# A change to a kernel

A Trainium2 kernel in raw Bass. Each change is traced through the code before it is run; then its result is given, and at the end why.

## The inputs

From the reference program:

~~~python
D_MODEL = 2048
BATCH = 1
SEQ = 512
DEPTH = 1
GRID_W = 64
CTX_LEN = 256
HEAD_DIM = 128
A_Q_HEADS = 6
A_KV_HEADS = 2
B_Q_HEADS = 6
B_KV_HEADS = 2
CONV_CH = D_MODEL - (A_Q_HEADS + B_Q_HEADS) * HEAD_DIM
CONV_WIDTH = 3
WINDOW = 128
Q_BLOCK = 128
ROPE_BASE = 10000.0
ROPE_PAIRS = HEAD_DIM // 4
NORM_EPS = 1e-6
NEG_INF = -1e30
ATTN_SCALE = HEAD_DIM ** -0.5
FFN_HIDDEN = ((8 * D_MODEL + 3 * 256 - 1) // (3 * 256)) * 256
KV_W_A = A_KV_HEADS * HEAD_DIM
KV_W_B = B_KV_HEADS * HEAD_DIM
OFF_AK = 0
OFF_AV = OFF_AK + KV_W_A
OFF_BK = OFF_AV + KV_W_A
OFF_BV = OFF_BK + KV_W_B
KV_COLS = OFF_BV + KV_W_B
OFF_AQ = KV_COLS
OFF_BQ = OFF_AQ + A_Q_HEADS * HEAD_DIM
OFF_CONV = OFF_BQ + B_Q_HEADS * HEAD_DIM
IN_COLS = OFF_CONV + 3 * CONV_CH
N_MOD = 6
kernel_name = "hybrid_parallel_groups_dit_block"
_drawn_inputs = setup_inputs
def setup_inputs(seed: int = 0) -> dict:
    key = jax.random.key(seed)
    ks = jax.random.split(key, 20)
    f32 = jnp.float32
    D, F, L = D_MODEL, FFN_HIDDEN, DEPTH
    def nrm(k, shape, scale):
        return jax.random.normal(k, shape, f32) * scale
    return {
        "x": nrm(ks[0], (BATCH, SEQ, D), 1.0),
        "c": nrm(ks[1], (BATCH, D), 1.0),
        "ctx": nrm(ks[2], (BATCH, CTX_LEN, D), 1.0),
        "c_ctx": nrm(ks[3], (D,), 1.0),
        "w_ada": nrm(ks[4], (L, D, N_MOD * D), D ** -0.5),
        "b_ada": nrm(ks[5], (L, N_MOD * D), 0.01),
        "g_mix_pre": 1.0 + nrm(ks[6], (L, D), 0.02),
        "g_mix_post": 1.0 + nrm(ks[7], (L, D), 0.02),
        "g_ffn_pre": 1.0 + nrm(ks[8], (L, D), 0.02),
        "g_ffn_post": 1.0 + nrm(ks[9], (L, D), 0.02),
        "w_in": nrm(ks[10], (L, D, IN_COLS), D ** -0.5),
        "q_norm": 1.0 + nrm(ks[11], (L, HEAD_DIM), 0.02),
        "k_norm": 1.0 + nrm(ks[12], (L, HEAD_DIM), 0.02),
        "sink": nrm(ks[13], (L, B_Q_HEADS), 1.0),
        "conv_w": nrm(ks[14], (L, CONV_WIDTH, CONV_CH), CONV_WIDTH ** -0.5),
        "w_out": nrm(ks[15], (L, D, D), D ** -0.5),
        "w_gate": nrm(ks[16], (L, D, F), D ** -0.5),
        "w_up": nrm(ks[17], (L, D, F), D ** -0.5),
        "w_down": nrm(ks[18], (L, F, D), F ** -0.5),
    }
def setup_inputs(seed=0):
    import zlib
    import numpy as np
    out = dict(_drawn_inputs(seed))
    spreads = {}
    factors = {'b_ada': 3.278,
     'g_mix_pre': 3.392,
     'g_mix_post': 4.75,
     'g_ffn_pre': 4.723,
     'g_ffn_post': 58.927,
     'q_norm': 35.022,
     'k_norm': 102.883,
     'sink': 8.0}
    for name, (base, spread) in spreads.items():
        noise = np.random.default_rng([zlib.crc32(name.encode()), seed]).standard_normal(out[name].shape)
        drawn = base * np.exp(spread * noise) if base else spread * noise
        out[name] = __import__('jax').numpy.asarray(drawn.astype(out[name].dtype))
    for name, factor in factors.items():
        out[name] = (out[name] * factor).astype(out[name].dtype)
    return out
~~~

## The kernel

This version passes the check below. Parts that the changes do not touch are left out, as marked.

~~~python
from contextlib import ExitStack
import concourse.bass as bass
from concourse import mybir
ALU = mybir.AluOpType
ACT = mybir.ActivationFunctionType
AX = mybir.AxisListType
F32 = mybir.dt.float32
F32R = mybir.dt.float32r
P = 128
D = 2048
KC = D // P
SEQ = 512
CTX = 256
TOK = SEQ + CTX
NQB = SEQ // P
HEADS = 12
A_HEADS = 6
GROUP = 3
# ... lines 19 to 21 left out
SCALE = float(P) ** -0.5
UCOLS = 256
UCH = 4
UNIT = UCH * UCOLS
RING = 4
# ... lines 27 to 30 left out
IN_JOBS = KV_JOBS + CONV_JOBS + Q_JOBS
# ... lines 32 to 34 left out
U_IN = ADA0_UNITS
U_OUT = U_IN + 4 * IN_JOBS
# ... lines 37 to 41 left out
ADA_ITEM = 4
LAG = 2
OUT_ORDER = (0, 3, 1, 2)
BASE = 16512
R_H = BASE
R_C = R_H + 65536
R_QKV = R_C + 32768
# ... lines 49 to 53 left out
def slot_in(u):
    v = u - U_IN
    return v % 2, ADA0_UNITS // 4 + v // 2 + 1
# ... lines 57 to 66 left out
def key_window(i):
    h, n = divmod(i, NQB)
    if h < A_HEADS:
        return 0, SEQ
    lo, hi = max(n - 1, 0), min(n + 2, NQB)
    return P * lo, P * (hi - lo)
def hybrid_block(nc, a, out):
# ... lines 74 to 76 left out
    def sem(name):
        return ctx.enter_context(nc.semaphore(name))
    with ctx:
        PS = ctx.enter_context(nc.psum_tensor("PS", [P, 8, 512], F32))
        psf = PS[:, :, :].rearrange("p b n -> p (b n)")
# ... lines 82 to 84 left out
        hhi = sb("hhi", [P, KC, SEQ], R_H, F32R)
# ... lines 86 to 91 left out
        qraw = sb("qraw", [P, 2, SEQ], R_C)
        qsq = sb("qsq", [P, 2, SEQ], R_C + 4096)
        qsw = sb("qsw", [P, 2, SEQ], R_C + 8192)
        gpre = sb("gpre", [P, 4, SEQ], R_C + 12288)
        gpost = sb("gpost", [P, 4, SEQ], R_C)
        zpad = sb("zpad", [P, 4, SEQ + 2], R_C + 20480)
        pt = sb("pt", [P, 2, 6, SEQ], R_C)
        prob = [sb(f"prob{n}", [P, TOK], R_C + 24576 + 3072 * n) for n in range(2)]
        ytok = sb("ytok", [P, NQB, D], R_C)
        xT = sb("xT", [P, KC, TOK], R_QKV)
        qT = sb("qT", [P, HEADS, SEQ], R_QKV)
        kT = sb("kT", [P, 4, TOK], R_QKV + 24576)
        vv = sb("vv", [P, 6, 512], R_QKV + 36864)
        ktmp = sb("ktmp", [P, 8, TOK], R_QKV)
        xtok2 = sb("xtok2", [P, NQB, D], R_QKV)
        grow = sb("grow", [P, D], R_QKV + 32768)
        h2t = sb("h2t", [P, 3, SEQ], R_QKV + 32768)
        diag = sb("diag", [P, KC, P], R_QKV + 40960)
        facc = sb("facc", [P, KC, SEQ], R_QKV)
# ... lines 111 to 119 left out
        def small(name, shape, dt=F32):
            n = 4
            for s in shape[1:]:
                n *= s
            t = sb(name, shape, at[0], dt)
            at[0] += (n + 31) // 32 * 32
            return t
        ident = small("ident", [P, P])
        ones = small("ones", [P, P])
        prob.append(sb("prob2", [P, TOK], at[0]))
        cosT = small("cosT", [P, SEQ])
        sinT = small("sinT", [P, SEQ])
        maskl = small("maskl", [P, P])
        maskr = small("maskr", [P, P])
        colA = small("colA", [P, 128])
        colB = small("colB", [P, 80])
        sil = small("sil", [P, 32])
        silp = small("silp", [P, 64 + 124], F32R)
        msum = small("msum", [P, 32, 4])
        modc = small("modc", [P, 96])
        modx = small("modx", [P, 32])
        gain = small("gain", [P, 5, KC])
        xss = small("xss", [P, 4, 6])
        qss = small("qss", [P, 4, 24])
        yss = small("yss", [P, NQB, OUT_JOBS])
        tss = small("tss", [P, 3, 4, NQB])
        ysq = small("ysq", [P, UCOLS])
        sinkc = small("sinkc", [P, A_HEADS])
        mx = small("mx", [P, 48])
        nb = small("nb", [P, 48])
        rsum = small("rsum", [P, 48])
        rinv = small("rinv", [P, 48])
        esink = small("esink", [P, 48])
# ... lines 153 to 181 left out
        unit_used = sem("unit_used")
# ... lines 183 to 185 left out
        x_turned = sem("x_turned")
        x_kept = sem("x_kept")
        row_kept = sem("row_kept")
        row_turned = sem("row_turned")
        mods = sem("mods")
        h_t = sem("h_t")
        h_hi = sem("h_hi")
        h_lo = sem("h_lo")
        ada_used = sem("ada_used")
        ada_sum = sem("ada_sum")
        mod_add = sem("mod_add")
        bank_act = sem("bank_act")
        bank_dve = sem("bank_dve")
        ksq = sem("ksq")
        kstat = sem("kstat")
        kswap = sem("kswap")
        kdone = sem("kdone")
        qswap = sem("qswap")
        qsq_made = sem("qsq_made")
        qsum = sem("qsum")
        qdone = sem("qdone")
        zdone = sem("zdone")
        conv_y = sem("conv_y")
        dchain = sem("dchain")
        s_done = sem("s_done")
        nb_done = sem("nb_done")
        p_done = sem("p_done")
# ... lines 213 to 220 stand in the diff
        g_diag = sem("g_diag")
        g_row = sem("g_row")
        g_kept = sem("g_kept")
        y_sq = sem("y_sq")
        y_gated = sem("y_gated")
        x1_done = sem("x1_done")
        x1_sq = sem("x1_sq")
# ... lines 228 to 250 left out
        def _(sp):
            def w_load(slot, src):
                sp.dma_start(stage[:, slot, :].rearrange("p (k n) -> p k n", k=UCH), src).then_inc(stage_in[slot], 16)
            for b in range(4):
                for k in range(KC):
# ... lines 256 to 272 left out
            with sp.Fori(0, OUT_JOBS) as j:
                for q in range(4):
                    k = UCH * OUT_ORDER[q]
                    src = v_out[:, k:k + UCH, bass.ds(j * UCOLS, UCOLS)]
                    sp.wait_ge(lo_ready, U_OUT - 1 + q + 4 * j)
# ... lines 278 to 297 left out
            sp.wait_ge(stored, 16 * NQB)
        @block.gpsimd
        def _(pool):
# ... lines 301 to 312 left out
            pool.wait_ge(x1_done, NQB)
            nc.gpsimd.memset(facc[:, :, :].rearrange("p c n -> p (c n)"), 0.0).then_inc(facc_zero, 1)
        @block.scalar
        def _(act):
            def copy_(dst, src):
                return nc.scalar.activation(dst, src, ACT.Copy)
            def split_hi(u, slot, count):
                act.wait_ge(stage_in[slot], 16 * count)
                act.wait_ge(unit_used, u - RING + 1)
                copy_(whi[:, u % RING, :], stage[:, slot, :]).then_inc(hi_ready, 1)
            def sqrt_(use, dst, src):
                act.wait_ge(rms, RSQRT_STEPS * use + 1)
                nc.scalar.activation(dst, src, ACT.Sqrt).then_inc(rms, 1)
            ld = lambda dst, src: act.dma_start(dst, src).then_inc(const_in, 16)
# ... lines 327 to 343 left out
            for t in range(6):
                src = a["x"][P * t:P * t + P, :] if t < 4 else a["ctx"][P * (t - 4):P * (t - 4) + P, :]
                act.dma_start(xtok[:, t, :], src).then_inc(x_in[t], 16)
            act.dma_start(maskl[:], a["mask_left"]).then_inc(mask_in, 16)
            act.dma_start(maskr[:], a["mask_right"]).then_inc(mask_in, 16)
            act.wait_ge(cols_ready, 1)
            nc.scalar.activation(sil[:], cA, ACT.Silu).then_inc(silu_ready, 1)
            def keep_row(b):
                act.wait_ge(unit_used, 16 * b + 16)
                if b:
                    act.wait_ge(row_turned, b)
                copy_(row4[:, :], psf[0:4, 1024 * (b % 2):1024 * (b % 2) + 1024]).then_inc(row_kept, 1)
            def keep_x(g):
                t, c = g // 4, g % 4
                act.wait_ge(x_turned, g + 1)
                copy_(xT[:, 4 * c:4 * c + 4, P * t:P * t + P],
                      PS[:, 4 + g % 2, :].rearrange("p (c n) -> p c n", c=4)).then_inc(x_kept, 1)
            for u in range(ADA0_UNITS):
                act.wait_ge(stage_in[u % RING], 16 * (u // RING + 1))
                if u >= RING:
                    act.wait_ge(unit_used, u - RING + 1)
                copy_(whi[:, u % RING, :], stage[:, u % RING, :]).then_inc(hi_ready, 1)
# ... lines 366 to 379 left out
            for u in range(U_IN, U_IN + 4):
                split_hi(u, *slot_in(u))
            act.wait_ge(x_turned, 24)
            for j in range(KC):
                act.wait_ge(h_t, 2 * j + 1)
                copy_(hhi[:, j, :], xT[:, j, 0:SEQ]).then_inc(h_hi, 1)
                act.wait_ge(h_t, 2 * j + 2)
# ... lines 387 to 394 stand in the diff
                    act.wait_ge(kdone, 2)
                else:
                    act.wait_ge(h_lo, 2 * KC)
                copy_(ktmp[:, 0, 0:SEQ], PS[:, 0, :]).then_inc(bank_act, 1)
                copy_(ktmp[:, 0:2, SEQ:TOK], PS[:, 2, :].rearrange("p (s n) -> p s n", s=2)).then_inc(bank_act, 1)
                act.wait_ge(bank_act, 4 * b + 2)
                swap(ktmp[:, 7, 0:SEQ], ktmp[:, 0, 0:SEQ], kswap)
# ... lines 402 to 405 left out
            def k_swap_second(b):
                act.wait_ge(bank_dve, 2 * b + 1)
                act.wait_ge(kdone, 2 * b + 1)
                swap(ktmp[:, 7, 0:SEQ], ktmp[:, 1, 0:SEQ], kswap)
            def v_job(b):
                act.wait_ge(unit_used, U_IN + 8 * b + 8)
                for t in (0, 4):
                    copy_(vv[:, t:t + 2, UCOLS * b:UCOLS * b + UCOLS],
                          PS[:, 3 + t // 2, :].rearrange("p (t n) -> p t n", t=2)).then_inc(bank_act, 1)
            def conv_job(j):
                act.wait_ge(unit_used, U_C + 4 * j + 4)
                if j == 4:
                    act.wait_ge(zdone, 2)
                for s in range(2):
                    c = 2 * (j % 2) + s
                    dst = (gpre[:, c, :], gpost[:, c, :], zpad[:, c, 1:SEQ + 1])[j // 2]
                    copy_(dst, PS[:, 2 * (j % 3) + s, :]).then_inc(bank_act, 1)
            def q_job(j):
                act.wait_ge(unit_used, U_Q + 4 * j + 4)
                if j == 0:
                    act.wait_ge(kdone, 4)
                    act.wait_ge(conv_y, 4)
                else:
                    act.wait_ge(qdone, 2 * j)
# ... lines 430 to 437 stand in the diff
                    for s in range(2):
                        nc.scalar.activation(qsq[:, s, :], qraw[:, s, :], ACT.Square).then_inc(qsq_made, 1)
            for u in range(U_IN + 4, U_OUT + 4):
                e = u - 3
                if e == U_IN + 4:
                    k_job(0)
                if e == U_IN + 6:
# ... lines 445 to 455 left out
                    v_job(1)
                if e > U_C and (e - U_C) % 4 == 0:
                    j = (e - U_C) // 4 - 1
                    if j < CONV_JOBS:
                        conv_job(j)
                    else:
# ... lines 462 to 472 stand in the diff
                lo, w = key_window(i)
                act.wait_ge(nb_done, i + 1)
                if i == 2:
                    act.wait_ge(qdone, HEADS)
                if i >= 3:
                    act.wait_ge(pt_turned, i - 2)
                sc = qss[:, 3, i:i + 1] if h < A_HEADS else SCALE
                nc.scalar.activation(prob[i % 3][:, 512 - w:TOK], psf[:, s0 + 512 - w:s0 + TOK], ACT.Exp,
                                     bias=nb[:, i:i + 1], scale=sc, accum_out=rsum[:, i:i + 1]).then_inc(p_done, 1)
                if h >= A_HEADS:
                    nc.scalar.activation(esink[:, i:i + 1], sinkc[:, h - A_HEADS:h - A_HEADS + 1], ACT.Exp,
                                         bias=nb[:, i:i + 1]).then_inc(es_done, 1)
            def keep_pt(i):
                h, n = divmod(i, NQB)
                lo, w = key_window(i)
                act.wait_ge(pt_turned, i + 1)
                if i == NQB:
# ... lines 490 to 497 stand in the diff
            for i in range(4 * HEADS + LAG):
                if i < 4 * HEADS:
# ... lines 500 to 507 stand in the diff
            def y_squares(j):
                for t in range(NQB):
                    act.wait_ge(bank_dve, 4 + 2 * j + t // 2 + 1)
                    if j or t:
                        act.wait_ge(y_sq, NQB * j + t)
                    nc.scalar.activation(ysq[:], ytok[:, t, UCOLS * j:UCOLS * j + UCOLS], ACT.Square,
                                         accum_out=yss[:, t, j:j + 1]).then_inc(y_sq, 1)
            def keep_gate_row(c):
                act.wait_ge(g_row, c + 1)
                copy_(grow[:, 512 * c:512 * c + 512], PS[:, 6 + c % 2, :]).then_inc(g_kept, 1)
            for u in range(U_OUT + 4, U_FFN + 4):
                e = u - 3
                if u < U_FFN:
                    split_hi(u, *slot_in(u))
                else:
                    act.wait_ge(stage_in[u - U_FFN], 16 * (ffn_fills(u - U_FFN) + 1))
                    act.wait_ge(unit_used, e)
                    copy_(whi[:, u % RING, :], stage[:, u - U_FFN, :]).then_inc(hi_ready, 1)
                if e in (U_OUT + 3, U_OUT + 4):
                    keep_gate_row(2 * (e - U_OUT - 3))
                    keep_gate_row(2 * (e - U_OUT - 3) + 1)
                if (e - U_OUT) % 4 == 0:
                    y_squares((e - U_OUT) // 4 - 1)
            sqrt_(4, tss[:, 0, 2, :], tss[:, 0, 1, :])
            for t in range(NQB):
# ... lines 533 to 538 left out
            for j in range(KC):
# ... lines 540 to 545 left out
                copy_(hhi[:, j, :], h2t[:, j % 3, :]).then_inc(h2_hi, 1)
            def squares(d):
                act.wait_ge(unit_used, U_END - 8)
# ... lines 549 to 556 left out
            def keep_f(c):
                act.wait_ge(f_turned, c + 1)
                for t in range(2):
                    copy_(facc_tok[:, c, t, :], PS[:, 4 + t, :]).then_inc(f_kept_act, 1)
            def ffn(g, last):
                for r in range(GROUP_UNITS):
                    def silu(half):
                        act.wait_ge(unit_used, U_FFN + 1 + r + GROUP_UNITS * g)
# ... lines 565 to 567 left out
                    def upper(half):
                        for s in range(2):
                            act.wait_ge(hid_done, 4 * g + 2 * half + s + 1)
                            copy_(hidhi[:, 2 * half + s, :], sg[:, s, :]).then_inc(hid_hi, 1)
# ... lines 572 to 575 left out
                    if last and r >= 16:
# ... lines 577 to 579 left out
                    if not (last and r >= GROUP_UNITS - RING):
                        act.wait_ge(stage_in[r % RING], 16 * (ffn_fills(r % RING) + r // RING + 2) + 96 * g)
                        act.wait_ge(unit_used, U_FFN + 1 + r + GROUP_UNITS * g)
                        copy_(whi[:, r % RING, :], stage[:, r % RING, :]).then_inc(hi_ready, 1)
            with act.Fori(0, GROUPS - 1) as g:
                ffn(g, False)
            ffn(GROUPS - 1, True)
            sqrt_(6, tss[:, 2, 2, :], tss[:, 2, 1, :])
# ... lines 588 to 597 stand in the diff
                                        ALU.subtract).then_inc(lo_ready, 1)
            def rsqrt_head(use, dst, sums, n):
                nc.vector.tensor_scalar(dst, sums, 1.0 / n, EPS, ALU.mult, ALU.add).then_inc(rms, 1)
            def rsqrt_tail(use, mean, root, tmp):
                n = RSQRT_STEPS * use + 2
                steps = (
                    lambda: nc.vector.reciprocal(root, root),
                    lambda: nc.vector.tensor_tensor(tmp, root, root, ALU.mult),
                    lambda: nc.vector.tensor_tensor(tmp, tmp, mean, ALU.mult),
                    lambda: nc.vector.tensor_scalar(tmp, tmp, -0.5, 1.5, ALU.mult, ALU.add),
# ... lines 608 to 626 left out
            for u in range(ADA0_UNITS):
                split_lo(u, u % RING)
# ... lines 629 to 642 left out
            nc.vector.tensor_tensor(modc[:, 0:32], msum[:, :, 0], bA[:, 0:32], ALU.add).then_inc(mods, 1)
            nc.vector.tensor_tensor(modx[:, :], msum[:, :, 1], bA[:, 0:32], ALU.add).then_inc(mods, 1)
# ... lines 645 to 651 left out
            def h_full(j):
                nc.vector.tensor_scalar(xT[:, j, 0:SEQ], xT[:, j, 0:SEQ], gain[:, 0, j:j + 1], modc[:, j:j + 1],
                                        ALU.mult, ALU.add).then_inc(h_t, 1)
                nc.vector.tensor_scalar(xT[:, j, SEQ:TOK], xT[:, j, SEQ:TOK], gain[:, 1, j:j + 1],
                                        modx[:, j:j + 1], ALU.mult, ALU.add).then_inc(h_t, 1)
# ... lines 657 to 670 left out
            def ada_step():
# ... lines 672 to 682 left out
                else:
                    nc.vector.scalar_tensor_tensor(acc[:], w, sil[:, k:k + 1], acc[:], ALU.mult, ALU.add)\
                        .then_inc(ada_used, 1)
            def mod_block(b, sums=PS[:, 6, 0:8]):
                dve.wait_ge(ada_sum, b + 1)
                nc.vector.tensor_tensor(modc[:, 32 + 8 * b:40 + 8 * b], sums,
                                        bA[:, 32 + 8 * b:40 + 8 * b], ALU.add).then_inc(mod_add, 1)
            def k_job(b):
                dve.wait_ge(unit_used, U_IN + 8 * b + 4)
                nc.vector.tensor_copy(ktmp[:, 1, 0:SEQ], PS[:, 1, :]).then_inc(bank_dve, 1)
            def k_mean(s):
                dve.wait_ge(kstat, s + 1)
                rsqrt_head(1 + s, ktmp[:, 4, :], psf[:, 3072:3072 + TOK], P)
            def k_finish(b, s):
                raw, part, res = ktmp[:, s, :], ktmp[:, 7, 0:SEQ], kT[:, 2 * b + s, :]
                dve.wait_ge(bank_dve, 2 * b + 1)
                dve.wait_ge(bank_act, 4 * b + 2)
                if b == 0:
# ... lines 701 to 703 left out
                    link(nc.vector.scalar_tensor_tensor(part, part, kgs, sinT[:], ALU.mult, ALU.mult))
                    link(nc.vector.scalar_tensor_tensor(t[:, 0:SEQ], raw[:, 0:SEQ], kg, cosT[:], ALU.mult, ALU.mult))
                    link(nc.vector.tensor_scalar(t[:, SEQ:TOK], raw[:, SEQ:TOK], kg, None, ALU.mult))
                    link(nc.vector.tensor_tensor(t[:, 0:SEQ], t[:, 0:SEQ], part, ALU.add))
                    nc.vector.tensor_tensor(res, t, ktmp[:, 5, :], ALU.mult).then_inc(kdone, 1)
                else:
                    dve.wait_ge(kswap, 64 * (s + 3))
                    link(nc.vector.tensor_tensor(part, part, sinT[:], ALU.mult))
                    link(nc.vector.tensor_tensor(res[:, 0:SEQ], raw[:, 0:SEQ], cosT[:], ALU.mult))
                    link(nc.vector.tensor_copy(res[:, SEQ:TOK], raw[:, SEQ:TOK]))
                    nc.vector.tensor_tensor(res[:, 0:SEQ], res[:, 0:SEQ], part, ALU.add).then_inc(kdone, 1)
            def v_job(b):
                dve.wait_ge(unit_used, U_IN + 8 * b + 8)
                nc.vector.tensor_copy(vv[:, 2:4, UCOLS * b:UCOLS * b + UCOLS],
                                      PS[:, 4, :].rearrange("p (t n) -> p t n", t=2)).then_inc(bank_dve, 1)
            def q_finish(j, heads=(0, 1)):
# ... lines 720 to 726 stand in the diff
                        link(nc.vector.scalar_tensor_tensor(res, raw, qg, cosT[:], ALU.mult, ALU.mult))
                    else:
                        link(nc.vector.tensor_tensor(part, part, sinT[:], ALU.mult))
                        link(nc.vector.tensor_tensor(res, raw, cosT[:], ALU.mult))
                    nc.vector.tensor_tensor(res, res, part, ALU.add).then_inc(qdone, 1)
            def z_job(j):
                for s in range(2):
# ... lines 734 to 736 left out
                    nc.vector.tensor_tensor(z, z, gpre[:, c, :], ALU.mult).then_inc(zdone, 1)
            def conv(c):
                dve.wait_ge(zdone, 3 + c)
                y = gpre[:, c, :]
                link(nc.vector.tensor_scalar(y, zpad[:, c, 0:SEQ], tap(0, c), None, ALU.mult))
                link(nc.vector.scalar_tensor_tensor(y, zpad[:, c, 1:SEQ + 1], tap(1, c), y, ALU.mult, ALU.add))
                link(nc.vector.scalar_tensor_tensor(y, zpad[:, c, 2:SEQ + 2], tap(2, c), y, ALU.mult, ALU.add))
                nc.vector.tensor_tensor(y, y, gpost[:, c, :], ALU.mult).then_inc(conv_y, 1)
            for u in range(U_IN + 4, U_OUT + 4):
# ... lines 746 to 765 left out
                if e == U_C:
                    dve.wait_ge(unit_used, U_C)
# ... lines 768 to 771 left out
                if e == U_Q + 15:
                    dve.wait_ge(qsum, 3)
                    rsqrt_head(3, qss[:, 0, :], PS[:, 7, 0:24], P)
                if e == U_Q + 18:
                    rsqrt_tail(3, qss[:, 0, :], qss[:, 1, :], qss[:, 2, :])
                    link(nc.vector.tensor_scalar(qss[:, 3, :], qss[:, 1, :], SCALE, None, ALU.mult))
# ... lines 778 to 783 left out
                if e == U_C + 24:
                    z_job(5)
                if e == U_C + 25:
                    conv(2)
                if e == U_C + 26:
                    conv(3)
                for _ in range(ada_steps(u)):
# ... lines 791 to 836 stand in the diff
                    .then_inc(o_lo, 1)
            def keep_conv_lo(c):
                dve.wait_ge(o_hi, c + 1)
# ... lines 840 to 864 stand in the diff
                nc.vector.tensor_tensor(gain[:, 2, :], modc[:, 32:48], g_mix_post, ALU.mult).then_inc(mods, 1)
                dve.wait_ge(mods, 5)
                for k in range(KC):
                    ins = nc.vector.tensor_scalar(diag[:, k, :], ident[:], gain[:, 2, k:k + 1], None, ALU.mult)
                    if k % 4 == 3:
                        ins.then_inc(g_diag, 1)
            def y_job(j):
                dve.wait_ge(unit_used, U_OUT + 4 * j + 4)
# ... lines 873 to 876 left out
            def y_gate(j):
                dve.wait_ge(y_sq, NQB * j + NQB)
                dve.wait_ge(g_kept, j // 2 + 1)
                y = ytok[:, :, UCOLS * j:UCOLS * j + UCOLS]
                g = grow[:, UCOLS * j:UCOLS * j + UCOLS].unsqueeze(1).broadcast_to([P, NQB, UCOLS])
                nc.vector.tensor_tensor(y, y, g, ALU.mult).then_inc(y_gated, 1)
            gate_diag()
            for u in range(U_OUT + 4, U_FFN + 4):
                e = u - 3
                if (e - U_OUT) % 4 == 0:
                    y_job((e - U_OUT) // 4 - 1)
                if (e - U_OUT) % 4 == 2 and e > U_OUT + 4:
                    y_gate((e - U_OUT) // 4 - 1)
                for _ in range(ada_steps(u)):
                    ada_step()
                if u == U_OUT + 29:
                    mod_block(7)
                split_lo(u, slot_in(u)[0] if u < U_FFN else u - U_FFN)
            dve.wait_ge(mod_add, 8)
            nc.vector.scalar_tensor_tensor(gain[:, 3, :], modc[:, 64:80], 1.0, g_ffn_pre, ALU.add, ALU.mult)\
# ... lines 897 to 903 left out
            dve.wait_ge(x2_in, 16 * NQB)
            for t in range(NQB):
                nc.vector.scalar_tensor_tensor(ytok[:, t, :], ytok[:, t, :], tss[:, 0, 2, t:t + 1], xtok2[:, t, :],
                                               ALU.mult, ALU.add).then_inc(x1_done, 1)
            dve.wait_ge(x1_sq, NQB)
# ... lines 909 to 932 left out
            def ffn(g, last):
                for r in range(GROUP_UNITS):
                    if r in (7, 15):
                        half = r // 8
                        dve.wait_ge(unit_used, U_FFN + 1 + r + GROUP_UNITS * g)
# ... lines 938 to 946 left out
                    if r >= 16:
                        d = r - 16
                        dve.wait_ge(unit_used, U_FFN + 1 + r + GROUP_UNITS * g)
# ... lines 950 to 971 left out
            for t in range(NQB):
                r1 = tss[:, 2, 2, t:t + 1]
                x1 = ytok[:, t, :]
                nc.vector.scalar_tensor_tensor(otok[:, t, 0:1536].rearrange("p (c n) -> p c n", c=3),
                                               facc_tok[:, 0:3, t, :], r1,
                                               x1[:, 0:1536].rearrange("p (c n) -> p c n", c=3),
                                               ALU.mult, ALU.add).then_inc(o_made, 1)
                nc.vector.scalar_tensor_tensor(otok[:, t, 1536:D], PS[:, 4 + t, :], r1, x1[:, 1536:D],
                                               ALU.mult, ALU.add).then_inc(o_made, 1)
        @block.tensor
        def _(pe):
            mm = nc.tensor.matmul
# ... lines 984 to 995 left out
            def turn_rows(b):
                pe.wait_ge(row_kept, b + 1)
                for q in range(8):
                    n = 4 * (8 * b + q)
                    last = nc.tensor.transpose(PS[:, 6, n:n + 4], row4[:, P * q:P * q + P], ident[0:4, 0:4])
                last.then_inc(row_turned, 1)
            pe.wait_ge(silp_ready, 2)
            for u in range(ADA0_UNITS):
# ... lines 1004 to 1008 left out
                for s in range(2):
                    mm(PS[:, 2 * (b % 2) + s, :], c4, whi[:, u % RING, 512 * s:512 * s + 512],
                       start=(k == 0), stop=False)
                    last = mm(PS[:, 2 * (b % 2) + s, :], c4, wlo[:, u % RING, 512 * s:512 * s + 512],
                              start=False, stop=(k == KC - 1))
                last.then_inc(unit_used, 1)
                if 24 <= u < 48:
# ... lines 1016 to 1020 left out
                    for i in range(4):
                        n = P * (4 * c + i)
                        last = nc.tensor.transpose(PS[:, 4 + g % 2, P * i:P * i + P], xtok[:, t, n:n + P], ident[:])
                    last.then_inc(x_turned, 1)
# ... lines 1025 to 1027 left out
            def ada_reduce(b, bank=6, col=0):
                pe.wait_ge(ada_used, 16 * b + 16)
                pe.wait_ge(mod_add, b)
                for q in range(8):
                    last = mm(PS[:, bank, col + q:col + q + 1], acc[:, P * q:P * q + P], ones[:, 0:1], start=True, stop=True)
                last.then_inc(ada_sum, 1)
            def k_units(b, first):
                for q in range(4):
                    u = U_IN + 8 * b + q
                    pe.wait_ge(lo_ready, u + 1)
                    for i in range(UCH):
# ... lines 1039 to 1041 left out
                        for s in range(2):
                            w = wt(u % RING, i, s)
                            three(PS[:, s, :], w, (hhi[:, k, :], hlo[:, k, :]), k == 0, k == KC - 1)
                            last = three(PS[:, 2, CTX * s:CTX * s + CTX], w, (chi[:, k, :], clo[:, k, :]),
                                         (k, s) == (0, 0), (k, s) == (KC - 1, 1))
                    last.then_inc(unit_used, 1)
            def k_sum(s):
# ... lines 1049 to 1052 left out
                mm(PS[:, 7, 0:CTX], ones[:], ktmp[:, 2 + s, SEQ:TOK], start=True, stop=True).then_inc(kstat, 1)
            def v_units(b):
                for q in range(4):
                    u = U_IN + 8 * b + 4 + q
                    pe.wait_ge(lo_ready, u + 1)
                    for i in range(UCH):
# ... lines 1059 to 1061 left out
                        for t in range(6):
# ... lines 1063 to 1066 left out
                            last = three(PS[:, 3 + t // 2, UCOLS * (t % 2):UCOLS * (t % 2) + UCOLS], x, w,
                                         k == 0 and t % 2 == 0, k == KC - 1 and t % 2 == 1)
                    last.then_inc(unit_used, 1)
# ... lines 1070 to 1084 left out
            def product(banks, slot, q, first, last_, x=(hhi, hlo), chunk_ready=None):
                for i in range(UCH):
# ... lines 1087 to 1089 left out
                    for s in range(2):
                        last = three(PS[:, banks + s, :], wt(slot, i, s), (x[0][:, k, :], x[1][:, k, :]),
                                     first and i == 0, last_ and i == UCH - 1)
                return last
            def q_sum(j):
                pe.wait_ge(qsq_made, 2 * j + 2)
                for s in range(2):
                    for n in range(NQB):
                        c = NQB * (2 * j + s) + n
                        last = mm(PS[:, 7, c:c + 1], qsq[:, s, P * n:P * n + P], ones[:, 0:1], start=True, stop=True)
                last.then_inc(qsum, 1)
            def q_units(i3, sums):
                for r in range(3):
                    pe.wait_ge(bank_act, 4 + 2 * r + 6 * i3)
                    for q in range(4):
                        n = 4 * r + q
                        pe.wait_ge(lo_ready, U_C + 1 + n + 12 * i3)
                        product(2 * r, n % RING, q, q == 0, q == 3).then_inc(unit_used, 1)
# ... lines 1108 to 1117 left out
            def scores(i):
                h, n = divmod(i, NQB)
                kv = h // GROUP
                lo, w = key_window(i)
                if n == 0:
                    pe.wait_ge(qdone, h + 1)
                if i >= 2:
                    pe.wait_ge(p_done, i - 1)
                s0 = 1024 * (i % 2)
                qb = qT[:, h, P * n:P * n + P]
                mm(psf[:, s0 + 512 - w:s0 + 512], qb, kT[:, kv, lo:lo + w], start=True, stop=True)
                mm(psf[:, s0 + 512:s0 + TOK], qb, kT[:, kv, SEQ:TOK], start=True, stop=True).then_inc(s_done, 1)
            def turn(i):
# ... lines 1131 to 1138 stand in the diff
                    ada_reduce(5, 5, CTX)
                if i == ADA_ITEM + KC - LAG + 1:
                    pe.wait_ge(mod_add, 6)
                for k in range(w // P):
                    s = 512 - w + P * k
                    nc.tensor.transpose(psf[:, 2048 + lo + P * k:2048 + lo + P * k + P], prob[i % 3][:, s:s + P], ident[:])
# ... lines 1145 to 1166 stand in the diff
                    k = k0 + i
                    w = (whi[:, q, UCOLS * i:UCOLS * i + UCOLS], wlo[:, q, UCOLS * i:UCOLS * i + UCOLS])
                    for t in range(NQB):
                        o = (hhi[:, k, P * t:P * t + P], hlo[:, k, P * t:P * t + P])
                        last = three(PS[:, banks + t // 2, UCOLS * (t % 2):UCOLS * (t % 2) + UCOLS], o, w,
                                     (q, i, t % 2) == (0, 0, 0), (q, i, t % 2) == (3, UCH - 1, 1))
                last.then_inc(unit_used, 1)
            def first_out_unit(q, chunks):
                pe.wait_ge(lo_ready, U_OUT + 1 + q)
                pe.wait_ge(o_lo, chunks)
                out_unit(0, q)
            def gate_row(c):
                pe.wait_ge(g_diag, c + 1)
                if c >= 2:
                    pe.wait_ge(g_kept, c - 1)
                for i in range(4):
                    last = mm(PS[:, 6 + c % 2, P * i:P * i + P], ones[:], diag[:, 4 * c + i, :], start=True, stop=True)
                last.then_inc(g_row, 1)
# ... lines 1185 to 1199 stand in the diff
            first_out_unit(3, 4 + HEADS)
# ... lines 1201 to 1208 stand in the diff
                        pe.wait_ge(bank_dve, 4 + 2 + 6 * i3)
                    for q in range(4):
                        pe.wait_ge(lo_ready, U_OUT + 5 + 4 * r + q + 12 * i3)
                        out_unit(2 * ((r + 1) % 3), q)
                    if r == 2:
                        ada_reduce(6 + i3)
            for q in range(4):
                pe.wait_ge(lo_ready, U_FFN - 3 + q)
                out_unit(2, q)
            def turn_x1(j):
                if j >= 2:
                    pe.wait_ge(h2_t, j - 1)
                for t in range(NQB):
                    last = mm(PS[:, 4 + j % 2, P * t:P * t + P], ytok[:, t, P * j:P * j + P], diag[:, t, :],
                              start=True, stop=True)
                last.then_inc(h2_turned, 1)
            def h2_chunk(j):
                if j + 2 < KC:
                    turn_x1(j + 2)
                pe.wait_ge(h2_lo, j + 1)
            pe.wait_ge(x1_diag, NQB)
            turn_x1(0)
            turn_x1(1)
            def turn_f(c):
# ... lines 1233 to 1236 left out
                for t in range(NQB):
                    for i in range(4):
                        last = nc.tensor.transpose(PS[:, 4 + t, P * i:P * i + P],
                                                   facc[:, 4 * c + i, P * t:P * t + P], ident[:])
                last.then_inc(f_turned, 1)
            def ffn(g, first=False, last=False):
                r = 0
                for job in range(4):
# ... lines 1245 to 1251 left out
                    for q in range(4):
                        pe.wait_ge(lo_ready, U_FFN + 1 + r + GROUP_UNITS * g)
                        product(2 * (job % 2), r % RING, q, q == 0, q == 3, (hhi, hlo),
                                h2_chunk if first and job == 0 else None).then_inc(unit_used, 1)
                        r += 1
                for d in range(8):
# ... lines 1258 to 1262 left out
                    product(2 * (d % 2), r % RING, 0, True, True, (hidhi, hidlo),
                            (lambda i: pe.wait_ge(hid_lo, 1 + i + 4 * g)) if d == 0 else None).then_inc(unit_used, 1)
# ... lines 1265 to 1273 left out
            pe.wait_ge(f_sqsum, KC)
            for t in range(NQB):
                last = mm(PS[:, 0, t:t + 1], fsum[:, P * t:P * t + P], ones[:, 0:1], start=True, stop=True)
            last.then_inc(f_stat, 1)
# ... lines 1278 to 1315 left out
~~~

## The check

Each version is built for the chip and then run in the instruction-level simulator with its race detector on. The run must end, and the outputs must be finite and agree with the reference within bounds. A version can fail by a data race, a semaphore race, a deadlock, NaN or inf, wrong values, a read of memory that it has not written, or a refusal by the build. The simulator fills memory that was never written with NaN and refuses most reads of bytes that still belong to an earlier tile.

## Change 1, to the kernel above

~~~diff
--- before.py
+++ after.py
@@ -213,8 +213,7 @@
         es_done = sem("es_done")
         pn_done = sem("pn_done")
         pt_turned = sem("pt_turned")
-        pt_lat = sem("pt_lat")
-        pt_ctx = sem("pt_ctx")
+        pt_kept = sem("pt_kept")
         o_done = sem("o_done")
         o_hi = sem("o_hi")
         o_lo = sem("o_lo")
@@ -387,8 +386,7 @@
                 copy_(chi[:, j, :], xT[:, j, SEQ:TOK]).then_inc(h_hi, 1)
             def swap(dst, src, done):
                 for s in range(4):
-                    act.dma_start(dst[32 * (s ^ 1):32 * (s ^ 1) + 32, :], src[32 * s:32 * s + 32, :])\
-                        .then_inc(done, 16)
+                    act.dma_start(dst[32 * (s ^ 1):32 * (s ^ 1) + 32], src[32 * s:32 * s + 32]).then_inc(done, 16)
             def k_job(b):
                 act.wait_ge(unit_used, U_IN + 8 * b + 4)
                 if b:
@@ -430,8 +428,7 @@
                 for s in range(2):
                     copy_(qraw[:, s, :], PS[:, 2 * (j % 3) + s, :]).then_inc(bank_act, 1)
                 act.wait_ge(bank_act, 20 + 2 * j + 2)
-                for s in range(2):
-                    swap(qsw[:, s, :], qraw[:, s, :], qswap)
+                swap(qsw[:, :, :], qraw[:, :, :], qswap)
                 if j < 3:
                     if j:
                         act.wait_ge(qsum, j)
@@ -462,11 +459,8 @@
                         q_job(j - CONV_JOBS)
                 if e == U_Q + 16:
                     sqrt_(3, qss[:, 1, :], qss[:, 0, :])
-                split_hi(u, *slot_in(u))
-            act.wait_ge(unit_used, U_OUT)
-            for c in range(4):
-                act.wait_ge(conv_y, c + 1)
-                copy_(hhi[:, 12 + c, :], gpre[:, c, :]).then_inc(o_hi, 1)
+                if u < U_OUT + 3:
+                    split_hi(u, *slot_in(u))
             def exp_item(i):
                 h = i // NQB
                 s0 = 1024 * (i % 2)
@@ -490,8 +484,16 @@
                     act.wait_ge(o_lo, 4)
                 if h >= 2:
                     act.wait_ge(o_done, h - 1)
-                copy_(pt[:, h % 2, lo // P:(lo + w) // P, P * n:P * n + P],
-                      psf[:, 2048 + lo:2048 + lo + w].rearrange("p (k n) -> p k n", n=P)).then_inc(pt_lat, 1)
+                kept = pt[:, h % 2, :, P * n:P * n + P]
+                turned = psf[:, 2048:2048 + TOK].rearrange("p (k n) -> p k n", n=P)
+                if w == SEQ:
+                    copy_(kept, turned).then_inc(pt_kept, 1)
+                else:
+                    copy_(kept[:, lo // P:(lo + w) // P], turned[:, lo // P:(lo + w) // P])
+                    copy_(kept[:, 4:6], turned[:, 4:6]).then_inc(pt_kept, 1)
+            def keep_conv_hi(c):
+                act.wait_ge(conv_y, c + 1)
+                copy_(hhi[:, 12 + c, :], gpre[:, c, :]).then_inc(o_hi, 1)
             def keep_o_hi(h):
                 act.wait_ge(o_done, h + 1)
                 copy_(hhi[:, h, :], PS[:, 6 + h % 2, :]).then_inc(o_hi, 1)
@@ -500,8 +502,12 @@
                     exp_item(i)
                 if i >= LAG:
                     keep_pt(i - LAG)
-                if i % 4 == 3 and i > 4:
-                    keep_o_hi(i // 4 - 1)
+                if i == 0:
+                    split_hi(U_OUT + 3, *slot_in(U_OUT + 3))
+                if 1 <= i < 5:
+                    keep_conv_hi(i - 1)
+                if i % 4 == 1 and i > 8:
+                    keep_o_hi(i // 4 - 2)
             keep_o_hi(HEADS - 1)
             for t in range(NQB):
                 act.dma_start(xtok2[:, t, :], a["x"][P * t:P * t + P, :]).then_inc(x2_in, 16)
@@ -588,10 +594,12 @@
         @block.vector
         def _(dve):
             own = [0]
-            def link(ins):
+            def mark(ins):
                 own[0] += 1
                 ins.then_inc(dchain, 1)
-                dve.wait_ge(dchain, own[0])
+                return own[0]
+            def link(ins):
+                dve.wait_ge(dchain, mark(ins))
             def split_lo(u, slot):
                 dve.wait_ge(hi_ready, u + 1)
                 nc.vector.tensor_tensor(wlo[:, u % RING, :], stage[:, slot, :], whi[:, u % RING, :].bitcast(F32),
@@ -720,7 +728,7 @@
                 for s in heads:
                     h = 2 * j + s
                     dve.wait_ge(bank_act, 20 + 2 * j + 2)
-                    dve.wait_ge(qswap, 128 * j + 128)
+                    dve.wait_ge(qswap, 64 * j + 64)
                     part, res, raw = qsw[:, s, :], qT[:, h, :], qraw[:, s, :]
                     if h < A_HEADS:
                         link(nc.vector.scalar_tensor_tensor(part, part, qgs, sinT[:], ALU.mult, ALU.mult))
@@ -791,46 +799,52 @@
                     ada_step()
                 if u == U_OUT + 2:
                     mod_block(4)
-                split_lo(u, slot_in(u)[0])
+                if u < U_OUT + 3:
+                    split_lo(u, slot_in(u)[0])
             dve.wait_ge(mask_in, 32)
-            def row_max(i):
+            def item(i):
                 h, n = divmod(i, NQB)
                 s0 = 1024 * (i % 2)
-                lo, w = key_window(i)
-                dve.wait_ge(s_done, i + 1)
-                if h >= A_HEADS:
-                    if n > 0:
-                        left = psf[:, s0 + 512 - w:s0 + 512 - w + P]
-                        link(nc.vector.tensor_tensor(left, left, maskl[:], ALU.add))
-                    if n < NQB - 1:
-                        right = psf[:, s0 + 512 - P:s0 + 512]
-                        link(nc.vector.tensor_tensor(right, right, maskr[:], ALU.add))
-                link(nc.vector.tensor_reduce(mx[:, i:i + 1], psf[:, s0 + 512 - w:s0 + TOK], AX.X, ALU.max))
-                if h < A_HEADS:
-                    nc.vector.tensor_scalar(nb[:, i:i + 1], mx[:, i:i + 1], qss[:, 3, i:i + 1], -1.0,
-                                            ALU.mult, ALU.mult).then_inc(nb_done, 1)
-                else:
-                    link(nc.vector.tensor_scalar(mx[:, i:i + 1], mx[:, i:i + 1], SCALE,
-                                                 sinkc[:, h - A_HEADS:h - A_HEADS + 1], ALU.mult, ALU.max))
-                    nc.vector.tensor_scalar(nb[:, i:i + 1], mx[:, i:i + 1], -1.0, None, ALU.mult)\
-                        .then_inc(nb_done, 1)
-            def normalise(i):
-                h = i // NQB
-                lo, w = key_window(i)
-                dve.wait_ge(p_done, i + 1)
-                if h >= A_HEADS:
-                    dve.wait_ge(es_done, i - NQB * A_HEADS + 1)
-                    link(nc.vector.tensor_tensor(rsum[:, i:i + 1], rsum[:, i:i + 1], esink[:, i:i + 1], ALU.add))
-                link(nc.vector.reciprocal(rinv[:, i:i + 1], rsum[:, i:i + 1]))
-                p = prob[i % 3][:, 512 - w:TOK]
-                nc.vector.tensor_scalar(p, p, rinv[:, i:i + 1], None, ALU.mult).then_inc(pn_done, 1)
-            def keep_pt(i):
-                h, n = divmod(i, NQB)
-                dve.wait_ge(pt_turned, i + 1)
-                if h >= 2:
-                    dve.wait_ge(o_done, h - 1)
-                nc.vector.tensor_copy(pt[:, h % 2, 4:6, P * n:P * n + P],
-                                      PS[:, 5, 0:CTX].rearrange("p (k n) -> p k n", n=P)).then_inc(pt_ctx, 1)
+                w = key_window(i)[1]
+                new, old = i < 4 * HEADS, i >= 1
+                o = slice(i - 1, i)
+                if new:
+                    dve.wait_ge(s_done, i + 1)
+                masked = False
+                if new and h >= A_HEADS and n > 0:
+                    left = psf[:, s0 + 512 - w:s0 + 512 - w + P]
+                    masked = mark(nc.vector.tensor_tensor(left, left, maskl[:], ALU.add))
+                summed = False
+                if old:
+                    dve.wait_ge(p_done, i)
+                if old and i - 1 >= NQB * A_HEADS:
+                    dve.wait_ge(es_done, i - NQB * A_HEADS)
+                    summed = mark(nc.vector.tensor_tensor(rsum[:, o], rsum[:, o], esink[:, o], ALU.add))
+                if new and h >= A_HEADS and n < NQB - 1:
+                    if masked:
+                        dve.wait_ge(dchain, masked)
+                    right = psf[:, s0 + 512 - P:s0 + 512]
+                    masked = mark(nc.vector.tensor_tensor(right, right, maskr[:], ALU.add))
+                if old:
+                    if summed:
+                        dve.wait_ge(dchain, summed)
+                    turned = mark(nc.vector.reciprocal(rinv[:, o], rsum[:, o]))
+                if new:
+                    if masked:
+                        dve.wait_ge(dchain, masked)
+                    link(nc.vector.tensor_reduce(mx[:, i:i + 1], psf[:, s0 + 512 - w:s0 + TOK], AX.X, ALU.max))
+                    if h < A_HEADS:
+                        nc.vector.tensor_scalar(nb[:, i:i + 1], mx[:, i:i + 1], qss[:, 3, i:i + 1], -1.0,
+                                                ALU.mult, ALU.mult).then_inc(nb_done, 1)
+                    else:
+                        link(nc.vector.tensor_scalar(mx[:, i:i + 1], mx[:, i:i + 1], SCALE,
+                                                     sinkc[:, h - A_HEADS:h - A_HEADS + 1], ALU.mult, ALU.max))
+                        nc.vector.tensor_scalar(nb[:, i:i + 1], mx[:, i:i + 1], -1.0, None, ALU.mult)\
+                            .then_inc(nb_done, 1)
+                if old:
+                    dve.wait_ge(dchain, turned)
+                    p = prob[(i - 1) % 3][:, 512 - key_window(i - 1)[1]:TOK]
+                    nc.vector.tensor_scalar(p, p, rinv[:, o], None, ALU.mult).then_inc(pn_done, 1)
             def keep_o_lo(h):
                 dve.wait_ge(o_hi, 4 + h + 1)
                 nc.vector.tensor_tensor(hlo[:, h, :], PS[:, 6 + h % 2, :], hhi[:, h, :].bitcast(F32), ALU.subtract)\
@@ -840,25 +854,21 @@
                 dve.wait_ge(conv_y, c + 1)
                 nc.vector.tensor_tensor(hlo[:, 12 + c, :], gpre[:, c, :], hhi[:, 12 + c, :].bitcast(F32),
                                         ALU.subtract).then_inc(o_lo, 1)
-            for i in range(4 * HEADS + LAG):
-                if i < 4 * HEADS:
-                    row_max(i)
-                if 1 <= i <= 4 * HEADS:
-                    normalise(i - 1)
+            for i in range(4 * HEADS + 1):
+                item(i)
                 if i < 2:
                     q_finish(Q_JOBS - 1, (i,))
-                if i == 2:
-                    dve.wait_ge(qdone, HEADS)
-                if i >= LAG:
-                    keep_pt(i - LAG)
+                if i == 1:
+                    split_lo(U_OUT + 3, slot_in(U_OUT + 3)[0])
                 if 2 <= i < 6:
                     keep_conv_lo(i - 2)
                 if ADA_ITEM <= i < ADA_ITEM + KC:
                     ada_step()
                 if i == ADA_ITEM + KC:
                     mod_block(5, PS[:, 5, CTX:CTX + 8])
-                if i % 4 == 0 and i > 4:
+                if i % 4 == 2 and i > 8:
                     keep_o_lo(i // 4 - 2)
+            keep_o_lo(HEADS - 2)
             keep_o_lo(HEADS - 1)
             def gate_diag():
                 dve.wait_ge(mod_add, 2)
@@ -1131,8 +1141,7 @@
                 lo, w = key_window(i)
                 pe.wait_ge(pn_done, i + 1)
                 if i:
-                    pe.wait_ge(pt_lat, i)
-                    pe.wait_ge(pt_ctx, i)
+                    pe.wait_ge(pt_kept, i)
                 else:
                     pe.wait_ge(bank_act, 8 + 2 * (CONV_JOBS + Q_JOBS))
                 if i == ADA_ITEM + KC - LAG:
@@ -1145,22 +1154,22 @@
                 for k in range(2):
                     last = nc.tensor.transpose(PS[:, 5, P * k:P * k + P], prob[i % 3][:, 512 + P * k:640 + P * k], ident[:])
                 last.then_inc(pt_turned, 1)
-            def values(h):
+            def values(h, keys):
                 kv = h // GROUP
-                pe.wait_ge(pt_lat, 4 * h + 4)
-                pe.wait_ge(pt_ctx, 4 * h + 4)
-                if h == 0:
-                    pe.wait_ge(mod_add, 5)
-                if h >= 2:
-                    pe.wait_ge(o_lo, 4 + h - 1)
+                if 4 in keys:
+                    pe.wait_ge(pt_kept, 4 * h + 4)
+                    if h == 0:
+                        pe.wait_ge(mod_add, 5)
+                    if h >= 2:
+                        pe.wait_ge(o_lo, 4 + h - 1)
                 o = PS[:, 6 + h % 2, :]
-                mm(o, vv[:, 4, P * kv:P * kv + P], pt[:, h % 2, 4, :], start=True, stop=False)
-                mm(o, vv[:, 5, P * kv:P * kv + P], pt[:, h % 2, 5, :], start=False, stop=False)
-                for k in range(4):
-                    q0, q1 = (0, SEQ) if h < A_HEADS else (P * max(k - 1, 0), P * min(k + 2, NQB))
-                    last = mm(o[:, q0:q1], vv[:, k, P * kv:P * kv + P], pt[:, h % 2, k, q0:q1], start=False,
+                for k in keys:
+                    every = h < A_HEADS or k >= 4
+                    q0, q1 = (0, SEQ) if every else (P * max(k - 1, 0), P * min(k + 2, NQB))
+                    last = mm(o[:, q0:q1], vv[:, k, P * kv:P * kv + P], pt[:, h % 2, k, q0:q1], start=(k == 4),
                               stop=(k == 3))
-                last.then_inc(o_done, 1)
+                if 3 in keys:
+                    last.then_inc(o_done, 1)
             def out_unit(banks, q):
                 k0 = UCH * OUT_ORDER[q]
                 for i in range(UCH):
@@ -1185,15 +1194,16 @@
             for i in range(4 * HEADS + LAG):
                 if i < 4 * HEADS:
                     scores(i)
-                if i % 4 == 2 and i > 4:
-                    values(i // 4 - 1)
+                if i >= 6 and i % 4 != 1:
+                    h, part = divmod(i - 6, 4)
+                    values(h, ((4, 5), (0, 1), (2, 3))[part])
                 if i == 4 * HEADS + 1:
                     pe.wait_ge(p_done, 4 * HEADS)
                     first_out_unit(0, 4 + 4)
                 if i >= LAG:
                     turn(i - LAG)
             first_out_unit(1, 4 + 4)
-            values(HEADS - 1)
+            values(HEADS - 1, (4, 5, 0, 1, 2, 3))
             first_out_unit(2, 4 + 8)
             gate_row(0)
             gate_row(1)
@@ -1201,8 +1211,7 @@
             gate_row(2)
             gate_row(3)
             pe.wait_ge(g_kept, 4)
-            pe.wait_ge(pt_lat, 4 * HEADS)
-            pe.wait_ge(pt_ctx, 4 * HEADS)
+            pe.wait_ge(pt_kept, 4 * HEADS)
             with pe.Fori(0, 2) as i3:
                 for r in range(3):
                     if r == 2:
~~~

### Trace

1. The hunks, in diff order:
 - Semaphores `pt_lat` and `pt_ctx` become the single `pt_kept`.
 - `swap` drops the trailing `, :`.
 - `q_job` makes one swap over `qsw[:, :, :]`, so four DMAs per job instead of eight.
 - ACT postpones `split_hi(U_OUT + 3)`, and the `unit_used` wait and conv copies leave the place before the loop.
 - ACT `keep_pt` copies all of `pt`, reading banks 4 and 5. `keep_conv_hi` is new.
 - The ACT loop puts the split at i=0, conv at i=1..4 and `keep_o_hi` at i=9, 13, ….
 - DVE gains `mark`, and `link` is built on it.
 - The `qswap` wait becomes `64 * j + 64`.
 - DVE merges `row_max` and `normalise` into `item`, and loses `keep_pt` with its waits on `pt_turned`, `o_done` and `qdone`.
 - The DVE loop moves `split_lo(U_OUT + 3)` and `keep_o_lo`.
 - PE `turn` and the final wait use `pt_kept`, and `values` is cut into three parts.

2. Swap. Four DMAs of 16 make 64 per job, which matches `64 * j + 64`. Can job j+1 add to `qswap` while job j is being awaited? `q_job(j)` waits `qdone, 2 * j`, and those increments follow job j-1's full `qswap` wait, so no. `kswap` still gets 64 per call. Source and destination step partitions only in dim 0, so the patterns are legal.

3. Postponed split. At u=U_OUT+3, e=U_OUT, so `q_job(5)` still runs there and waits `unit_used` at U_OUT. `split_hi(U_OUT + 3)` waits `unit_used, u - RING + 1` = U_OUT. Could conv chunks overwrite `hhi[:, 12..15]` while the last q product reads them? The removed wait was exactly U_OUT, and the split at i=0 repeats it before `keep_conv_hi` at i=1. On DVE, `split_lo` at i=1 waits for a `hi_ready` that ACT produces at i=0 after `exp_item(0)`. That needs only DVE `item(0)`, so there is no cycle. The increments of `lo_ready` stay in order.

4. Early `exp_item(0)`. `prob0` starts at R_C+24576, over `zpad` (20480..28704). Is conv still reading it? `q_job(0)` waits `conv_y, 4` on ACT, well before. `pt` slot 1 (12288..24576) covers `gpre`: `keep_pt(4)` waits `o_lo, 4`, and `keep_conv_lo` has finished with `gpre` by then. `pt` slot 0 covers `qraw`, `qsq` and `qsw`: ACT waits `qdone, HEADS` in `exp_item(2)`, ahead of `keep_pt(0)` in the same trip. `prob2` over `cosT`/`sinT` is covered by the same wait.

5. `keep_pt` on ACT. With w=512, `kept` and `turned` are both [P, 6, 128], and the source spans banks 4 and 5; the Trainium skill allows one instruction to read several PSUM banks. With a narrow window the two copies cover the window blocks and blocks 4:6, and the increment sits on the second; the Trainium skill describes ScalarE's queue as strict FIFO. For such heads `values` reads `pt` key k < 4 only for query blocks k-1..k+1, which are the written ones. `turn(i)` waits `pt_kept, i`, so both banks have been read first.

6. `item`. At i=0 only the new half runs; at i=48 only the old half.
 - At i=25 (head 6, n=1): left mask marked; `p_done` 25, `es_done` 1 and the sum marked; wait for the left mask, right mask marked; wait for the sum, reciprocal marked; wait for the right mask, reduce and scale by links; wait for the reciprocal, multiply with `pn_done`.
 - Each dependent pair has a wait. `es_done` i-24 matches the former i-1-24+1.
 - `scores(i)` for i>=2 waits `p_done, i - 1`, and `exp_item(i)` waits `nb_done, i + 1`, so the score banks alternate safely. `prob[i % 3]` reuse waits `pt_turned, i - 2`.

7. `values` and outputs. Parts run at i=4h+6, 4h+7 and 4h+8; `start` holds only for k=4 and `stop` only for k=3. Head 10 ends at i=48, and head 11 follows the loop. Bank 6/7 reuse waits `o_lo, 4 + h - 1`; DVE produces it for head h-2 at i=4h+2, ahead of PE's need at 4h+6. ACT `keep_o_hi` covers heads 0..10 at i=9..49, then 11. DVE covers 0..9 at i=10..46, then 10 and 11. Counts reach 16, and no cycle shows. `first_out_unit` keeps its `o_lo` thresholds.

8. The waits that left with DVE's `keep_pt`. The `o_done` and `qdone` waits served writes to `pt` that are now ACT's, and ACT has both. `dve.wait_ge(pt_turned, i + 1)` also stood in front of `mod_block(5, PS[:, 5, CTX:CTX + 8])` at i = ADA_ITEM+KC = 20. There the old order was `keep_pt(18)`, with `pt_turned` at 19, and then `mod_block(5)`. Does anything else now order that bank 5 read?

9. PE, trip i=20: `scores(20)`, then values, then `turn(18)`. Since ADA_ITEM+KC-LAG = 18, `turn(18)` runs `ada_reduce(5, 5, CTX)`, whose last matmul raises `ada_sum` to 6. With no further wait it then issues its bank 4 transposes and two transposes into `PS[:, 5, P * k:P * k + P]`, columns 0..255 of bank 5. The guard `pe.wait_ge(mod_add, 6)` comes only in `turn(19)`.

10. DVE, trip i=20: `item(20)` waits `s_done` 21 (raised by `scores(20)`, before `turn(18)`) and `p_done` 20 (`exp_item(19)`, ACT trip 19). Neither implies `pt_turned` 19. `mod_block(5)` then waits `ada_sum, 6`, which is raised before the bank 5 transposes. So a DVE read of bank 5 on all partitions and PE writes to bank 5 have no order between them. ACT's `keep_pt(18)`, waiting only on `pt_turned` 19, also reads bank 5 unordered with that DVE read.

11. Do disjoint columns (256..263 against 0..255) save it? The Trainium skill's PSUM page says that two engines on one bank and quadrant collide even at disjoint columns, reads against reads included, and that PSUM must be guarded by bank. They do not. The passing code's `mod_add, 6` wait protects these same disjoint columns in `turn(19)`, so it works at bank granularity. In time, `item(20)` has a long reduce before `mod_block`, so the accesses may happen not to overlap; the lack of order remains.

12. Weighing. Semaphore counts, buffer reuse and the wait graph close elsewhere, and no build limit or unwritten read appears. The fault met first is the unordered bank 5 access around `mod_block(5)` at trip 20, left by removing DVE's `pt_turned` wait. The forecast is a data race of the PSUM bank kind; the doubt is whether disjoint columns that rarely coincide in time get reported.

Verdict before the run: it fails with a data race (chance of passing: 29 in 100).

### Result

The version failed with a data race.

~~~text
PsumBankConflict: PSUM bank conflict (core 0): DVE READ(PS) and the earlier PE WRITE(PS) both use PSUM bank 5, partitions 0-31, and nothing orders them: the earlier instruction is PE instruction #2754 and engine DVE is only synchronized with PE instructions through #2748.
Prior Instruction I-7421 :  PE Matmult out=[dt.float32@PS_set+2688:[[4096, 128], [1, 128]]] in=[dt.float32@ident_87_set:[[128, 128], [1, 128]], dt.float32@prob0_66_set+640:[[768, 128], [1, 128]]] start_tensor_calc=True stop_tensor_calc=True is_transpose=True tile_size=(128, 128) tile_position=(0, 0)  update:S[pt_turned]++1
Current Instruction I-3571 : DVE TensorTensor wait:S[ada_sum]>=6 out=[dt.float32@modc_99_set+72:[[96, 128], [1, 8]]] in=[dt.float32@PS_set+2816:[[4096, 128], [1, 8]], dt.float32@colA_94_set+72:[[128, 128], [1, 8]]] op=AluOpType.add  update:S[mod_add]++1
~~~

## Trying a fix

Steps 8 to 11 found it: `mod_block(5)` (I-3571) waits only `ada_sum` 6, matching DVE's knowledge through PE #2748, while transpose #2754 belongs to `turn(18)`. ACT's `keep_pt(18)` now also reads bank 5, so DVE needs `pt_kept` 19, which implies `pt_turned` 19.

~~~diff
--- before.py
+++ after.py
@@ -866,4 +866,5 @@
                     ada_step()
                 if i == ADA_ITEM + KC:
+                    dve.wait_ge(pt_kept, ADA_ITEM + KC - LAG + 1)
                     mod_block(5, PS[:, 5, CTX:CTX + 8])
                 if i % 4 == 2 and i > 8:
~~~

The wait orders both the transposes of `turn(18)` and ACT's copy before the DVE read; `mod_add` 6 still holds back `turn(19)` and therefore `keep_pt(19)`. `item(20)` has already raised `nb_done` 21 and `pn_done` 20, so ACT and PE can reach item 18's copy and no cycle forms. Later `pt_kept` increments follow the counted ones on ACT. The remaining risk is a second fault in the merged copies or the interleaved DVE chain. Chance of passing: 87 in 100.

The patched version passed the check.

The run confirms that one wait closes the reported conflict and that nothing else stops the check; the patched version was not run on a chip. The patch cures the fault and undoes no line of the change. It gives up DVE's freedom to run `mod_block(5)` before ACT's `keep_pt(18)`. Waiting for `pt_turned` 19 alone would leave those two reads of bank 5 unordered, and no run tested that.

## Why change 1 failed

The deciding rule is that of the Trainium skill's PSUM page, two engines on one bank and quadrant must be ordered, disjoint columns and pairs of reads included; the message applies it to a read and an earlier write at disjoint columns. In the first kernel `keep_pt(18)` on DVE waited for `pt_turned` 19 just before `mod_block(5)`, and ACT's copy read only bank 4.

On a chip an actual overlap raises an error and can return wrong data; whether these accesses overlap in time was not run.

The trace in hindsight. Steps 8 to 10 decided it, and step 11 supplied the bank rule. One detail of step 10 is inexact: `keep_pt(18)` waits for `o_done` 3 as well as `pt_turned` 19, which gives no order with the DVE read, so the conclusion holds.

The result settles the doubt in step 12: the checker reported the missing order at disjoint columns, and its message speaks of order and not of an overlap in time. Step 10's second pair, ACT's `keep_pt(18)` against the DVE read of bank 5, follows from the code but was not reported; the patched version orders it too, so no run shows it alone.

Step 3 rests partly on left-out lines for what feeds `stage_in` and `unit_used`; the patched version keeps that order and ran to the end.

To carry over. When a PSUM evacuation moves from one engine to another, list each later access to the same bank and quadrant by the engine that lost the wait, and check that it is still ordered with every other engine's use of that bank and quadrant, even at disjoint columns.
